# A change to a kernel

A Trainium2 kernel in raw Bass. Each change is traced through the code before it is run; then its result is given, and at the end why.

## The inputs

From the reference program:

~~~python
D_MODEL = 1024
BATCH = 1
SEQ = 256
DEPTH = 2
GRID_W = 64
CTX_LEN = 256
BLOCK = 128
EPS = 1e-6
ROPE_THETA = 10000.0
A_HEADS = 8
A_KV_HEADS = 2
A_HEAD_DIM = 128
A_Q = A_HEADS * A_HEAD_DIM
A_KV = A_KV_HEADS * A_HEAD_DIM
B_WIDTH = 512
B_CONV = 31
EVEN_IN = A_Q + 2 * A_KV + 2 * B_WIDTH
EVEN_OUT = A_Q + B_WIDTH
C_HEADS = 16
C_KV_HEADS = 2
C_HEAD_DIM = 64
C_WINDOW = 128
C_Q = C_HEADS * C_HEAD_DIM
C_KV = C_KV_HEADS * C_HEAD_DIM
D_INNER = 1024
D_HEAD_DIM = 64
D_HEADS = D_INNER // D_HEAD_DIM
D_STATE = 128
D_GROUPS = 2
D_CONV = 5
D_CHUNK = 128
D_XBC = D_INNER + 2 * D_GROUPS * D_STATE
ODD_CTX_LO = C_Q
ODD_CTX_HI = C_Q + 2 * C_KV + D_XBC + 2 * D_HEADS
ODD_IN = ODD_CTX_HI + D_INNER
ODD_OUT = C_Q + D_INNER
FFN_HIDDEN = -(-8 * D_MODEL // (3 * 256)) * 256
kernel_name = 'hybrid_prefix_diffusion_trunk'
~~~

The reference program's inputs, by name, type and shape:

~~~text
x: float32 [1, 256, 1024]
c: float32 [1, 1024]
ctx: float32 [1, 256, 1024]
c_ctx: float32 [1024]
mod_w: float32 [2, 1024, 6144]
mod_b: float32 [2, 6144]
norm1_g: float32 [2, 1024]
norm2_g: float32 [2, 1024]
ffn_w_in: float32 [2, 1024, 5632]
ffn_w_out: float32 [2, 2816, 1024]
ev_w_in: float32 [1, 1024, 2560]
ev_w_out: float32 [1, 1536, 1024]
ev_q_g: float32 [1, 128]
ev_k_g: float32 [1, 128]
ev_dw_w: float32 [1, 31, 512]
ev_dw_b: float32 [1, 512]
ev_cn_g: float32 [1, 512]
ev_cn_b: float32 [1, 512]
od_w_in: float32 [1, 1024, 3872]
od_w_out: float32 [1, 2048, 1024]
od_q_g: float32 [1, 64]
od_k_g: float32 [1, 64]
od_sink: float32 [1, 16]
od_conv_w: float32 [1, 5, 1536]
od_conv_b: float32 [1, 1536]
od_dt_bias: float32 [1, 2, 16]
od_A_log: float32 [1, 2, 16]
od_D: float32 [1, 16]
od_gnorm_g: float32 [1, 1024]
~~~

## The kernel

This version passes the check below. Parts that the changes do not touch are left out, as marked.

~~~python
import math
from contextlib import ExitStack
import numpy as np
import concourse.bass as bass
from concourse import mybir
F32 = mybir.dt.float32
F32R = mybir.dt.float32r
BF16 = mybir.dt.bfloat16
ALU = mybir.AluOpType
ACT = mybir.ActivationFunctionType
AX = mybir.AxisListType
P = 128
D = 1024
KD = D // P
LAT = 256
CTX = 256
T = LAT + CTX
TT = T // P
LT = LAT // P
# ... lines 20 to 27 left out
S_HEADS, S_HD, S_STATE, S_GROUPS, S_CONV = 16, 64, 128, 2, 5
S_INNER = S_HEADS * S_HD
XBC_T = (S_INNER + 2 * S_GROUPS * S_STATE) // P
FFN = 2816
HALF = (12, 10)
BC = 256
RAW_SLOTS = 4
# ... lines 35 to 92 left out
DWB, CNG, CNB, CVB, GNG, CVEC, AQG, AKG, CQG, CKG, CVW = 128, 132, 136, 140, 152, 160, 176, 177, 178, 179, 180
# ... lines 94 to 109 left out
def build_trunk(nc, a, out):
    with ExitStack() as ctx:
# ... lines 112 to 119 left out
        def region(size):
            start = place[0]
            place[0] += (size + 31) // 32 * 32
            assert place[0] <= base + room, (place[0], base + room)
            return start
        def view(name, shape, offset, dtype=F32):
            return nc.alloc_sbuf_tensor_at(name, [P] + list(shape), dtype, offset=offset)
        r_x, r_h, r_big = region(KD * T * 4), region(2 * KD * T * 4), region(2 * 12 * T * 4)
        r_raw, r_split = region(RAW_SLOTS * 8192), region(4 * 8192)
        r_const, r_misc = region(CONST_N * 4), region(29632)
        X = view("X", [KD, T], r_x)
# ... lines 131 to 142 left out
        vec = view("vec", [VEC_N], region(VEC_N * 4))
        cvec = view("cvec", [KD, 32], region(1024))
        mod = view("mod", [DEPTH, 48, 2], region(768))
        gain = view("gain", [4, KD, 2], region(256))
        rows = view("rows", [96], region(384))
        qsc = view("qsc", [TT, 16], region(256))
        r_sm = region(192)
# ... lines 150 to 157 stand in the diff
        vrow = view("vrow", [3, P], r_big)
        n_h = view("n_h", [4, T], r_misc)
        n_h0 = view("n_h0", [KD, T], r_misc)
# ... lines 161 to 191 left out
        stack = view("stack", [32], r_misc + 28672)
        dts = view("dts", [8, TT * 32], r_misc + 24576)
        dt_, da = dts[:, 6, :], dts[:, 7, :]
        XB = view("XB", [XBC_T, 2, LAT + S_CONV - 1], r_big)
        r_xc = r_big + 24960
        XC = view("XC", [10, T], r_xc)
# ... lines 198 to 222 stand in the diff
        f_gate = view("f_gate", [2, T], r_misc)
        f_h = view("f_h", [2, T], r_misc + 4096)
        otile = view("otile", [LT, D], r_h)
        def cst(name, lo=0, hi=None, p0=0, p1=P):
            s, n = CONST_COLS[name]
            return const[p0:p1, s + lo:s + (n if hi is None else hi)]
        acc = psum("acc", [P, 4, 512])
        pmod = psum("pmod", [P, 512])
        p5 = psum("p5", [P, 512])
        p67 = psum("p67", [P, 2, 512])
# ... lines 233 to 239 stand in the diff
                S[name] = sem(name)
            return S[name]
        raw_loaded = [s(f"raw_loaded{i}") for i in range(RAW_SLOTS)]
        hi_split, lo_split, block_done = s("hi_split"), s("lo_split"), s("block_done")
# ... lines 244 to 275 left out
        NW = lambda: sum(i[0] == "w" for i in stream)
        def add_ffn(l):
            FF.append((len(stream), NW()))
            for half, nt in enumerate(HALF):
                t0 = sum(HALF[:half])
# ... lines 281 to 298 left out
        C_OUT = NW()
# ... lines 300 to 302 left out
        stream += od_out_blocks[1:]
        add_ffn(1)
# ... lines 305 to 311 stand in the diff
        w_index = {r: n for n, r in enumerate(w_raw)}
        m_index = {r: n for n, r in enumerate(m_raw)}
        def raw_block(r, kt, cols=BC):
            return raw[:, r % RAW_SLOTS, 0:kt * cols].rearrange("p (k n) -> p k n", k=kt)
        def split_block(w, kt, cols=BC):
# ... lines 317 to 336 left out
        def _(sp):
            for t in range(0, TT, LT):
                src = (a["x"] if t < LT else a["ctx"])[0]
                sp.dma_start(xin[:, t:t + LT, :], src.rearrange("(t p) d -> p t d", p=P)).then_inc(s("x_loaded"), 16)
# ... lines 341 to 377 left out
            def load_ffn(l):
                r, w = FF[l]
                for half, nt in enumerate(HALF):
                    t0 = sum(HALF[:half])
# ... lines 382 to 430 left out
            sp.wait_ge(s("out_stored"), 16 * 2 * LT)
        def splitters(eng, kind):
            def split(w, it=None, parts=(0, 1)):
# ... lines 434 to 436 left out
                if kind == "hi":
                    eng.wait_ge(raw_loaded[r % RAW_SLOTS], at(16 * (r // RAW_SLOTS + 1), it, 16))
                    if w >= 2:
                        eng.wait_ge(block_done, at(w - 1, it, 4))
# ... lines 441 to 447 left out
                else:
                    for part in parts:
                        c0, c1 = ((0, 4 * cols), (4 * cols, n))[part]
                        eng.wait_ge(hi_split, at(2 * w + part + 1, it, 8))
                        nc.vector.tensor_tensor(w_lo[:, w % 2, c0:c1], raw[:, r % RAW_SLOTS, c0:c1],
                                                w_hi[:, w % 2, c0:c1].bitcast(F32), ALU.subtract).then_inc(lo_split, 1)
            return split
        def conv_C(i):
            if i < 10:
                return (XC[:, i, :].rearrange("p (s t) -> p s t", s=2), lambda tap: XB[:, i, :, tap:tap + LAT])
            return Cc[:, i - 10, :], lambda tap: XB[:, i, 0, tap:tap + LAT]
        LOW_DVE = (0, 1, 3, 5, 7)
# ... lines 460 to 466 stand in the diff
            return j + (j > 1)
        def cvw(tap, i):
# ... lines 469 to 496 left out
        def _(pool):
            step = Chain(pool, s("pool_step"))
            nc.gpsimd.memset(U[:, :, :, :], 0.0).then_inc(s("pads_A"), 1)
            for f in range(KD):
# ... lines 501 to 505 left out
                nc.gpsimd.tensor_tensor(Hlo[:, f, :], n_h0[:, f, :], Hhi[:, f, :].bitcast(F32), ALU.subtract)\
                    .then_inc(s("h_lo"), 1)
            pool.wait_ge(s("h_lo"), 3 * KD)
# ... lines 509 to 525 stand in the diff
            split = splitters(act, "hi")
            A = nc.scalar.activation
# ... lines 528 to 530 left out
            def square(n, f, t, updates=0):
# ... lines 532 to 537 left out
                A(n_sq[:, f % 2, 0:t], X[:, f, 0:t], ACT.Square).then_inc(s("sq_ready"), 1)
            for f in range(1, KD, 2):
                act.wait_ge(s("xT_done"), f + 1)
                A(X[:, f, :], acc[:, f % 4, :], ACT.Copy).then_inc(s("xT_act"), 1)
# ... lines 542 to 584 left out
            for n, (kind, _, _) in enumerate(blocksA):
# ... lines 586 to 603 left out
                if kind in ("k", "q"):
# ... lines 605 to 610 left out
                    A(QK[:, 2 * nk:2 * nk + 2, :], acc[:, lo:lo + 2, :], ACT.Copy,
                      scale=vec[:, g0:g0 + 1]).then_inc(read_act, 1)
# ... lines 613 to 617 left out
            A(qsc[:, :, :], p5[:, 0:P].rearrange("p (t h) -> p t h", t=TT)[:, :, 0:16], ACT.Sqrt, scale=1.0 / A_HD,
              bias=epsc[:, 0:1]).then_inc(s("qsc_root"), 1)
            def attention(layer, units, O_hi, tile_units, pr, prT, nk_of, qcol, at_end, sink=None, between=None):
# ... lines 621 to 625 left out
                def exp(u):
# ... lines 627 to 631 left out
                    A(pr[:, u % 3, c0 * P:T], sbank[u % 3][:, c0 * P:T], ACT.Exp, scale=qcol(u),
                      bias=sm[:, u % 3, 1:2], accum_out=sm[:, u % 3, 2:3]).then_inc(s("exp_done"), 1)
# ... lines 634 to 662 left out
            def conv_activation():
                split(A_OUT + 1)
                for n, i in enumerate(CONV_ORDER):
# ... lines 666 to 669 left out
                    step(A(yz[:, i % 2, :], yc[:, i, :], ACT.Silu, scale=vec[:, CNG + i:CNG + i + 1],
                           bias=vec[:, CNB + i:CNB + i + 1]))
# ... lines 672 to 722 left out
            nq = 0
# ... lines 724 to 731 left out
            for n, (kind, _, _) in enumerate(blocksC):
# ... lines 733 to 735 left out
                if n == 5:
# ... lines 737 to 740 left out
                    A(dts[:, 2, 0:32], ALOG, ACT.Exp).then_inc(s("spexp_ready"), 1)
# ... lines 742 to 751 left out
                act.wait_ge(block_done, w + n + 1)
                if kind == "x":
# ... lines 754 to 764 left out
                    else:
                        A(XB[:, 10:12, 0, 2:2 + LAT], acc[:, lo:lo + 2, 0:LAT], ACT.Copy).then_inc(read_act, 1)
                elif kind == "dt":
                    A(dtT[:, :], acc[:, lo, :], ACT.Copy).then_inc(read_act, 1)
                elif kind == "kv":
                    step(A(sqK, acc[:, lo, :].rearrange("p (s t) -> p s t", s=2), ACT.Square))
                    step(A(Kc[:, :], acc[:, lo, :], ACT.Copy, scale=vec[:, CKG:CKG + 1]))
                    A(vT[:, :], acc[:, lo + 1, :], ACT.Copy).then_inc(read_act, 1)
                elif kind == "q":
                    if nq >= 2:
                        act.wait_ge(s("aux_done"), 5 + nq)
                    step(A(sqQ[nq % 2], acc[:, lo:lo + 2, 0:LAT], ACT.Square))
                    A(Q[:, 2 * nq:2 * nq + 2, :], acc[:, lo:lo + 2, 0:LAT], ACT.Copy, scale=vec[:, CQG:CQG + 1])\
                        .then_inc(read_act, 1)
                    if nq == 0:
                        act.wait_ge(s("aux_done"), 6)
                        A(kroot, p5[:, :].rearrange("p (s t) -> p s t", s=2), ACT.Sqrt, scale=1.0 / C_HD, bias=epsc[:, 0:1])\
# ... lines 782 to 838 stand in the diff
                        act.wait_ge(s("yn_C"), f + 1)
                        A(mixC_hi[:, 8 + f, :], yN[:, f, :], ACT.Copy).then_inc(s("mixC_hi_done"), 1)
            def exp_pair(p):
# ... lines 842 to 845 left out
                for e in range(2):
                    h = 2 * tile + e
                    A(probC[:, p % 3, e, :], acc[:, 2 * (p % 2) + e, :], ACT.Exp, scale=qsc[:, t, h:h + 1],
                      bias=smC[:, p % 3, 1, e:e + 1], accum_out=smC[:, p % 3, 2, e:e + 1]).then_inc(s("expC_done"), 1)
                act.wait_ge(s("skC_ready"), p + 1)
                A(smC[:, p % 3, 3, :], smC[:, p % 3, 7, :], ACT.Exp).then_inc(s("sinkC_done"), 1)
            def out_hi_C(tile):
                act.wait_ge(s("pvC_done"), 2 * tile + 2)
                A(mixC_hi[:, tile, :], p5[:, 0:LAT], ACT.Copy).then_inc(s("o_hi"), 1)
            exp_pair(0)
            for p in range(PAIRS):
# ... lines 857 to 861 left out
                A(probTC[:, p % 2, :, :], p67[:, :, :], ACT.Copy).then_inc(s("pTC_copied"), 1)
# ... lines 863 to 870 left out
            act.wait_ge(s("oT_done1"), 4 * LT)
            A(otile[:, 1, 512:1024], OUT_BANK[1][1][:, :], ACT.Copy).then_inc(s("out_ready1"), 1)
        @block.vector
        def _(dve):
# ... lines 875 to 877 left out
            V_.memset(epsc[:, :], EPS).then_inc(s("cvec_zero"), 1)
# ... lines 879 to 883 left out
                    step(V_.tensor_tensor(both_parts[0:4, :], cst("ident", 0, 2, 0, 4), cst("ident", 2, 4, 0, 4), ALU.add))
# ... lines 885 to 1156 left out
            def conv_centre(u):
# ... lines 1158 to 1160 left out
                for i in {CONV_STATS + 3: (0, 1), CONV_STATS + 4: (2, 3)}.get(u, ()):
                    dve.wait_ge(s("mu_mm"), 1)
                    V_.scalar_tensor_tensor(out=yc[:, i, :], in0=pmod[:, :], scalar=-1.0 / B_WIDTH, in1=Y[:, i, :],
                                            op0=ALU.mult, op1=ALU.add).then_inc(s("yc_ready"), 1)
# ... lines 1165 to 1167 left out
            def conv_norm():
                split(A_OUT + 1)
                dve.wait_ge(s("lrs_spread"), 1)
                for i in CONV_ORDER:
                    V_.tensor_tensor(yc[:, i, :], yc[:, i, :], pmod[:, :], ALU.mult).then_inc(s("yn_ready"), 1)
                for n, i in enumerate(CONV_ORDER):
                    dve.wait_ge(s("mixA_hi"), n + 1)
                    V_.tensor_tensor(hid_lo[:, 8 + i, :], yz[:, i % 2, :], hid_hi[:, 8 + i, :].bitcast(F32),
                                     ALU.subtract).then_inc(s("mixA_lo"), 1)
            attention(0, hid_hi, hid_lo, prob, lambda u: (0, 4) if u % 4 < 2 else (2, 2),
                      lambda u: qsc[:, u % 4, u // 4:u // 4 + 1], conv_norm, between=conv_centre)
            def update(l, g0, pair, m, t, it=None, norm=0):
                for i in range(2):
                    if i and norm:
                        ins.then_inc(s("x_first"), 1)
                        dve.wait_ge(block_done, LAST[norm - 1])
# ... lines 1184 to 1193 left out
            def out_projection(w, l, t, first=0):
                for n, (pair, _) in enumerate(OUT_ORDER[l]):
                    if n >= first:
                        split(w + n + 1)
                    if n in (2, 3, 5):
                        dve.wait_ge(block_done, w + n + 1)
# ... lines 1200 to 1204 left out
            mod_copy(3)
            V_.tensor_copy(identB[:, :], cst("ident")).then_inc(s("maskB_ready"), 1)
# ... lines 1207 to 1212 stand in the diff
                hid = sum(HALF) // 2 * l
                for half, nt in enumerate(HALF):
                    R = FFN_READS[l][2 * half]
                    def up(w, q, it, pair, per, hi, lo):
                        split(w + q + 1, it)
                        dve.wait_ge(block_done, at(w + q + 1, it, 4))
# ... lines 1219 to 1223 left out
                        V_.tensor_tensor(lo, f_h[:, :, 0:t], hi.bitcast(F32), ALU.subtract).then_inc(s("hid_lo_done"), 1)
# ... lines 1225 to 1236 left out
                    if half == 0:
# ... lines 1238 to 1241 left out
                        with dve.Fori(0, 2) as it:
                            for q in range(4):
                                split(w + q + 2, it)
                                if q % 2:
                                    dve.wait_ge(block_done, at(w + q + 1, it, 4))
                                    update(l, G2, q // 2, 2 * (q // 2), t, it)
                    else:
                        for q in range(8):
# ... lines 1250 to 1254 left out
                            elif q % 2:
                                dve.wait_ge(block_done, w + q + 1)
                                update(l, G2, (q // 2) % 2, 2 * (q // 2), t)
                            if l == 1 and q == 6:
                                dve.wait_ge(s("oT_done0"), 4 * LT)
# ... lines 1260 to 1264 left out
            def softplus():
                dve.wait_ge(s("spexp_ready"), 1)
                DTR, e, z2, q, tmp = dts[:, 0, :], dts[:, 1, :], dts[:, 4, :], dts[:, 5, :], dts[:, 3, :]
                step(V_.tensor_scalar(tmp, e, 2.0, None, ALU.add))
# ... lines 1269 to 1272 left out
                for odd in (13, 11, 9, 7, 5, 3):
                    step(V_.scalar_tensor_tensor(out=q, in0=q, scalar=1.0 / odd, in1=z2, op0=ALU.add, op1=ALU.mult))
# ... lines 1275 to 1280 stand in the diff
                                        op1=ALU.mult).then_inc(s("da_ready"), 1)
# ... lines 1282 to 1288 stand in the diff
            def btok_copy(k):
                dve.wait_ge(s("bT_done"), k + 1)
                t = XS_TILES[2 * k]
                V_.tensor_copy(Btok[:, t:t + 2, :], (p6, p5)[k][:, :].rearrange("p (t n) -> p t n", t=2))\
                    .then_inc(s("btok_ready"), 1)
            def xw(n):
                t = SRC[n][0]
# ... lines 1296 to 1298 left out
                else:
                    dve.wait_ge(s("xs_act"), 4)
                    dve.wait_ge(s("xs_dve"), 4)
                    dve.wait_ge(s("xw_used"), n - 1)
                V_.tensor_tensor(XW[:, n % 2, :].rearrange("p (b h n) -> p b h n", b=4, h=4), by_head(XS[t]),
                                 head_cols(DW[:, n, :]), ALU.mult).then_inc(s("xw_ready"), 1)
# ... lines 1305 to 1322 left out
            for n, (kind, _, _) in enumerate(blocksC):
                if n:
                    split(w + n + 1)
                if n == 13:
                    dve.wait_ge(s("aux_done"), 10)
                    V_.tensor_copy(qrowC[:, 0:P], p7[0:16, 0:P])
                    V_.tensor_copy(qrowC[:, P:LAT], p7[32:48, 0:P]).then_inc(s("qrow_ready"), 1)
# ... lines 1330 to 1350 left out
                if n == 4:
                    dve.wait_ge(s("dtT_done"), 1)
                    dve.wait_ge(s("rows_loaded"), 64)
                    V_.tensor_tensor(dts[:, 0, :].rearrange("p (t h) -> p t h", t=TT),
                                     p7[:, 0:TT * 32].rearrange("p (t h) -> p t h", t=TT),
                                     DTB.unsqueeze(1).to_broadcast([P, TT, 32]), ALU.add).then_inc(s("dt_ready"), 1)
                if n == 7:
                    softplus()
                if n == 8:
                    conv_pair(5)
                    dve.wait_ge(s("aux_done"), 6)
# ... lines 1362 to 1368 left out
                        for e in range(2):
                            ins = V_.tensor_copy(K2[64 * e:64 * e + 64, g, :], Kc[64 * g:64 * g + 64, :])
# ... lines 1371 to 1376 stand in the diff
                    rope(Q[:, 2 * nq:2 * nq + 2, :], p6[:, :].rearrange("p (s t) -> p s t", s=2), ropeC, both(cst("cosC")),
# ... lines 1378 to 1413 stand in the diff
            def gate_y(b):
                dve.wait_ge(s("inter_mm"), 2 * b + 2)
                for i in range(2):
                    f = 2 * b + i
                    y = XC[:, f, 0:LAT]
# ... lines 1419 to 1440 stand in the diff
            def gated_norm(p):
                if p == 0:
                    dve.wait_ge(s("yrt_ready"), 1)
                    step(V_.reciprocal(yrs[:, :], yrs[:, :]))
                if p < 4:
                    for f in (2 * p, 2 * p + 1):
                        V_.scalar_tensor_tensor(out=yN[:, f, :], in0=XC[:, f, 0:LAT],
                                                scalar=vec[:, GNG + f:GNG + f + 1], in1=yrs[:, :], op0=ALU.mult,
                                                op1=ALU.mult).then_inc(s("yn_C"), 1)
                if 2 <= p < 6:
                    for f in (2 * p - 4, 2 * p - 3):
                        dve.wait_ge(s("mixC_hi_done"), f + 1)
                        V_.tensor_tensor(mixC_lo[:, 8 + f, :], yN[:, f, :], mixC_hi[:, 8 + f, :].bitcast(F32),
                                         ALU.subtract).then_inc(s("mixC_lo_done"), 1)
            def softmax_pairs(v, u):
# ... lines 1456 to 1471 left out
                if v is not None:
# ... lines 1473 to 1476 left out
                    V_.scalar_tensor_tensor(out=sv[:, 7, :], in0=sv[:, 5, :], scalar=-1.0, in1=SINK[:, heads2],
                                            op0=ALU.mult, op1=ALU.add).then_inc(s("skC_ready"), 1)
# ... lines 1479 to 1507 left out
        def _(pe):
            mm = nc.tensor.matmul
            ident = cst("ident")
            def T_(o, x, n=P):
                return nc.tensor.transpose(o, x, cst("ident", 0, n, 0, n))
# ... lines 1513 to 1591 left out
            def part_ready(w, part, it=None, per=0):
# ... lines 1593 to 1972 left out
            for n, (kind, _, _) in enumerate(blocksC):
# ... lines 1974 to 1983 left out
                elif kind == "dt":
# ... lines 1985 to 1992 left out
                    ins.then_inc(block_done, 1)
                elif n > 1:
# ... lines 1995 to 1997 left out
                    product([acc[:, lo + m, 0:t] for m in range(2)], w_h, w_l, H(t), KD,
                            upper=lambda: part_ready(w + n, 1)).then_inc(block_done, 1)
                if n == 3:
                    pe.wait_ge(read_act, C_READS[2][1])
                    pe.wait_ge(s("stack_ready"), 1)
# ... lines 2003 to 2009 left out
                if n == 8:
                    pe.wait_ge(s("mod_ready"), 5)
                    for t in range(TT):
                        ins = T_(pmod[:, t * P:(t + 1) * P], vT[:, t * P:(t + 1) * P])
                    ins.then_inc(s("vT_done"), 1)
                if n == 9:
# ... lines 2016 to 2027 stand in the diff
                    pe.wait_ge(s("ex_ready"), 1)
                    xs_turn(0)
# ... lines 2030 to 2053 left out
            for n in range(4):
                c, g = n // 2, n % 2
                ins = mm(pmod[:, n * P:(n + 1) * P], XC[:, 8 + g, c * P:(c + 1) * P], Cc[:, g, c * P:(c + 1) * P],
                         start=True, stop=True)
            ins.then_inc(s("cb_mm"), 1)
# ... lines 2059 to 2120 stand in the diff
                    pe.wait_ge(s("expC_done"), 2 * p - 2)
                for e in range(2):
                    rows_ = slice(64 * e, 64 * e + 64)
                    mm(acc[:, 2 * (p % 2) + e, :], Q[rows_, tile, t * P:(t + 1) * P], K2[rows_, tile // 4, :],
                       start=True, stop=False, skip_group_check=True)
# ... lines 2126 to 2138 left out
            def pv_pair(p):
# ... lines 2140 to 2143 left out
                for j in range(TT):
                    for e in range(2):
                        ins = mm(p5[64 * e:64 * e + 64, t * P:(t + 1) * P],
# ... lines 2147 to 2152 stand in the diff
                if p + 2 < PAIRS:
                    scores_pair(p + 2)
                for k in MOD_STEPS_C.get(p, ()):
# ... lines 2156 to 2165 left out
            ffn(1, LAT)
            out_turn(1)
SEG = [(b, c) for b in range(4) for c in range(2)]
# ... lines 2169 to 2179 stand in the diff
OUT_ORDER = ([(0, 0), (1, 0), (0, 1), (1, 1), (2, 0), (2, 1), (3, 0), (3, 1)],
             [(0, 1), (1, 1), (0, 0), (1, 0), (2, 1), (2, 0), (3, 1), (3, 0)])
CONV_ORDER = (2, 3, 0, 1)
# ... lines 2183 to 2206 left out
~~~

## The check

Each version is built for the chip and then run in the instruction-level simulator with its race detector on. The run must end, and the outputs must be finite and agree with the reference within bounds. A version can fail by a data race, a semaphore race, a deadlock, NaN or inf, wrong values, a read of memory that it has not written, or a refusal by the build. The simulator fills memory that was never written with NaN and refuses most reads of bytes that still belong to an earlier tile.

## Change 1, to the kernel above

~~~diff
--- before.py
+++ after.py
@@ -150,8 +150,8 @@
         sm, smC = view("sm", [3, 8], r_sm), view("smC", [3, 8, 2], r_sm)
         identB = view("identB", [P], region(256), BF16)
         maskB = view("maskB", [2, P], region(512), BF16)
-        ysum = view("ysum", [4], region(32))
-        epsc = view("epsc", [1], region(32))
+        small = view("small", [8], region(32))
+        ysum, epsc = small[:, 0:4], small[:, 4:5]
         DTB, ALOG, DSK, SINK = rows[:, 0:32], rows[:, 32:64], rows[:, 64:80], rows[:, 80:96]
         assert VEC_N == DWW + B_CONV * BT
         xin = view("xin", [TT, D], r_h)
@@ -198,25 +198,24 @@
         Cc = view("Cc", [S_GROUPS, LAT], r_xc + 10 * T * 4)
         HF = view("HF", [2, KD, T], r_h)
         XS = [HF[:, t // 2, 4 * (t % 2):4 * (t % 2) + 4, LAT:T] for t in range(TT)]
-        XDT = [[HF[:, c, 4 * d:4 * d + 4, 0:LAT] for d in range(2)] for c in range(LT)]
         state = view("state", [4, 2, 512], r_big)
         Btok = view("Btok", [TT, S_GROUPS * S_STATE], r_big + 12288)
         XW = view("XW", [2, S_INNER], r_big + 16384)
-        Cd = view("Cd", [4, 512], r_big + 16384)
         Dcol = view("Dcol", [KD], region(32))
         ysq = view("ysq", [2, LAT], r_misc + 24576 + 512)
         yN = view("yN", [KD, LAT], r_h + 20480)
         yrs = view("yrs", [LAT], r_h + 28672)
-        EX = view("EX", [8, 16], r_xc + 22528)
+        EX = view("EX", [14, 16], r_xc + 22528)
         DW = view("DW", [6, 16], r_xc + 22528 + 1024)
-        row_exp = X[0:16, 6:8, LAT:T]
-        row_store = nc.dram_tensor("row_store", (4, 16, P), F32).ap()
-        CD = [XC[:, 8, :], XC[:, 9, :]] + [Cd[:, i, :] for i in range(4)]
-        CB = X[:, :, LAT:LAT + P]
+        Xb = view("Xb", [KD, 2 * T], r_x, BF16)
+        rowF, rowG = Xb[:, 4, 2 * LAT:2 * T], Xb[:, 5, 2 * LAT:2 * T]
+        restF, restG = X[32:48, 6:8, LAT:T], X[0:16, 6:8, LAT:T]
+        sel = view("sel", [2, 16], region(64), BF16)
+        CB = X[:, 0:4, LAT:LAT + P]
         sqQ = [X[:, 2 * i:2 * i + 2, LAT:T] for i in range(2)]
         sqK = X[:, 4:6, LAT:T]
         kroot = X[:, 6:8, LAT:T]
-        qrowC = X[0:16, 4, LAT:T]
+        qrowC = X[0:16, 0, LAT:T]
         ropeC = modc[:, :].rearrange("p (s t) -> p s t", s=2)
         probC = view("probC", [3, 2, T], r_h)
         probTC = view("probTC", [2, 2, T], r_h + 12288)
@@ -233,7 +232,6 @@
         p6, p7 = p67[:, 0, :], p67[:, 1, :]
         sbank = [acc[:, 0, :], acc[:, 1, :], p7[:, :]]
         po = [p5, p6]
-        stbank = [acc[:, 0, :], acc[:, 1, :], acc[:, 2, :], acc[:, 3, :], p5[:, :], p6[:, :], pmod[:, :], p7[:, :]]
         S = {}
         def s(name):
             if name not in S:
@@ -305,7 +303,8 @@
         A_OUT = len(blocksA)
         LAST = (A_OUT + 8, C_IN, C_OUT + 8)
         idle = (C_OUT + 1) % 2 * 8192
-        rx = view("rx", [4, 512], r_split + idle)
+        from_w = view("from_w", [2, S_INNER], r_split + idle)
+        SCALED = {(0, 0): from_w[:, 0, :], (1, 0): from_w[:, 1, :], (1, 1): XW[:, 0, :], (0, 1): XW[:, 1, :]}
         seg = view("seg", [4, 512], r_split + 16384 + idle)
         w_raw = [r for r, i in enumerate(stream) if i[0] == "w"]
         m_raw = [r for r, i in enumerate(stream) if i[0] == "mod"]
@@ -460,7 +459,10 @@
         XS_BANK = (p5, pmod, p5, pmod, p7, p5, pmod, p7)
         ROT_BANK = (p6, p5)
         OUT_BANK = ((p5, p6), (p7, pmod))
-        RB = (p5, p6, p7)
+        RB = lambda q: (p5[:, :], p6, p7, acc[:, 3 if q < 12 else 1, :])[q % 4]
+        pssy = acc[:, 0, 0:LAT]
+        two = lambda x: x.rearrange("p (a n) -> p a n", a=2)
+        heads4 = lambda x: x.rearrange("p (h i) -> p h i", h=4)
         def xs_half(k):
             return XS[XS_TILES[k // 2]][:, 2 * (k % 2):2 * (k % 2) + 2, :]
         def x_block(j):
@@ -509,17 +511,8 @@
             nc.gpsimd.memset(XB[:, :, :, 0:2], 0.0).then_inc(s("pads_C"), 1)
             nc.gpsimd.memset(XB[:, :, :, 2 + LAT:4 + LAT], 0.0).then_inc(s("pads_C"), 1)
             pool.wait_ge(s("pads_C"), 2)
-            pool.wait_ge(block_done, C_OUT)
-            pool.wait_ge(s("da_ready"), 1)
-            for k, (b, c) in enumerate(SEG):
-                if k >= 2:
-                    pool.wait_ge(s("seg_mm"), k - 1)
-                for d in range(2):
-                    at_ = 32 * c + 16 * d + 4 * b
-                    nc.gpsimd.tensor_tensor(rx[:, (2 * k + d) % 4, :].rearrange("p (h i) -> p h i", h=4),
-                                            cst(("upto", "from")[d]).unsqueeze(1).to_broadcast([P, 4, P]),
-                                            dts[:, 7, at_:at_ + 4].unsqueeze(2).to_broadcast([P, 4, P]), ALU.mult)\
-                        .then_inc(s("rx_ready"), 1)
+            pool.wait_ge(s("aux_done"), 6)
+            nc.gpsimd.memset(X[:, 4:6, LAT:T], 0.0).then_inc(s("parts_zero"), 1)
         @block.scalar
         def _(act):
             step = Chain(act, s("act_step"))
@@ -782,57 +775,50 @@
                             .then_inc(s("krt_ready"), 1)
                         act.wait_ge(s("vT_done"), 1)
                         A(Vc[:, :, :], pmod[:, :].rearrange("p (t n) -> p t n", t=TT), ACT.Copy).then_inc(s("v_ready"), 1)
+                        act.wait_ge(s("da_ready"), 1)
+                        step(A(dts[:, 1, 0:64], dts[:, 1, 0:64], ACT.Ln))
+                        A(dts[:, 1, 0:64], dts[:, 1, 0:64], ACT.Copy, scale=-1.0).then_inc(s("lnd_ready"), 1)
                     if nq == 2:
                         act.wait_ge(s("cum_mm"), 1)
                         act.wait_ge(s("k2_ready"), 1)
-                        A(row_exp, p5[0:16, :].rearrange("p (a n) -> p a n", a=2), ACT.Exp).then_inc(s("row_exp_ready"), 1)
-                        A(EX[:, :, :], pmod[:, 0:128].rearrange("p (n h) -> p n h", n=8), ACT.Exp)\
+                        act.wait_ge(s("parts_zero"), 1)
+                        A(rowF[0:16, :], p5[0:16, :], ACT.Copy).then_inc(s("part_ready"), 1)
+                        A(rowG[32:48, :], p5[32:48, :], ACT.Copy).then_inc(s("part_ready"), 1)
+                        A(EX[:, :, :], pmod[:, 0:224].rearrange("p (n h) -> p n h", n=14), ACT.Exp)\
                             .then_inc(s("ex_ready"), 1)
-                        act.wait_ge(s("row_exp_ready"), 1)
-                        for c in range(2):
-                            act.dma_start(row_store[2 * c:2 * c + 2, :, :].rearrange("d h i -> h d i"),
-                                          row_exp[:, c, :].rearrange("h (d i) -> h d i", d=2)).then_inc(s("row_stored"), 16)
+                    if nq == 3:
+                        act.wait_ge(s("rest_ready"), 2)
+                        A(two(rowF[32:48, :]), restF, ACT.Copy).then_inc(s("part_ready"), 1)
+                        A(two(rowG[0:16, :]), restG, ACT.Copy).then_inc(s("part_ready"), 1)
                     nq += 1
                 elif kind == "z":
                     f = 2 * (n - 12)
                     A(Z[:, f:f + 2, :], acc[:, lo:lo + 2, 0:LAT], ACT.Silu).then_inc(read_act, 1)
-            def rows_out(q):
-                (b, c), d = SEG[q // 2], q % 2
-                act.dma_start(CD[q % 6], row_store[2 * c + d, 4 * b:4 * b + 4, :].rearrange("h i -> (h i)")
-                              .partition_broadcast(P)).then_inc(s(f"cd_loaded{q % 6}"), 16)
             act.wait_ge(s("qsc_copied"), 1)
             A(qsc[:, 0:LT, :], qsc[:, 0:LT, :], ACT.Sqrt, scale=1.0 / C_HD, bias=epsc[:, 0:1]).then_inc(s("qsc_root"), 1)
-            act.wait_ge(s("row_stored"), 32)
             act.wait_ge(s("cb_mm"), 1)
-            rows_out(0)
-            rows_out(1)
+            A(CB, pmod[:, :].rearrange("p (n i) -> p n i", n=4), ACT.Copy).then_inc(s("cb_ready"), 1)
             for k in range(4):
                 act.wait_ge(s("xw_used"), (2, 2, 5, 5)[k])
-                A(state[:, k // 2 * 2, k % 2, :], stbank[k // 2 * 4 + k % 2], ACT.Copy).then_inc(s("state_act"), 1)
-            act.wait_ge(s("xw_used"), 6)
+                A(state[:, k // 2 * 2, k % 2, :], (acc[:, 0, :], acc[:, 1, :], p5[:, :], p6)[k], ACT.Copy)\
+                    .then_inc(s("state_act"), 1)
             def square_y(b):
                 for f in (2 * b, 2 * b + 1):
                     act.wait_ge(s("yg_ready"), f + 1)
                     if f >= 2:
                         act.wait_ge(s("ssy_mm"), f - 1)
                     A(ysq[:, f % 2, :], XC[:, f, 0:LAT], ACT.Square).then_inc(s("ysq_ready"), 1)
-            for q in range(2, 6):
-                rows_out(q)
-            for k in range(8):
-                act.wait_ge(s("seg_mm"), k + 1)
-                if k >= 2:
-                    act.wait_ge(s("intra_mm"), k - 1)
-                A(seg[:, (2 * k + 1) % 4, :], RB[k % 3][:, :], ACT.Exp).then_inc(s("decay_ready"), 1)
-                if 1 <= k < 6:
-                    act.wait_ge(s("inter_mm"), k)
-                    for q in (2 * k + 4, 2 * k + 5):
-                        rows_out(q)
-                if k % 2 == 1 and k > 1:
-                    square_y(k // 2 - 1)
+            for q in range(16):
+                act.wait_ge(s("seg_mm"), q + 1)
+                if q >= 4:
+                    act.wait_ge(s("intra_mm"), q // 2 - 1)
+                A(seg[:, q % 4, :], RB(q), ACT.Exp).then_inc(s("decay_ready"), 1)
+                if q % 4 == 3 and q > 3:
+                    square_y(q // 4 - 1)
             A(sm[:, 0, 7:8], epsc[:, 0:1], ACT.Sqrt)
             square_y(3)
             act.wait_ge(s("ssy_mm"), KD)
-            A(yrs[:, :], pmod[:, 0:LAT], ACT.Sqrt, scale=1.0 / S_INNER, bias=epsc[:, 0:1]).then_inc(s("yrt_ready"), 1)
+            A(yrs[:, :], pssy, ACT.Sqrt, scale=1.0 / S_INNER, bias=epsc[:, 0:1]).then_inc(s("yrt_ready"), 1)
             def gated_hi(p):
                 if 1 <= p <= 4:
                     for f in (2 * p - 2, 2 * p - 1):
@@ -1207,6 +1193,9 @@
             step(V_.tensor_tensor(stack[:, :], cst("ident", 0, 32), cst("ident", 32, 64), ALU.add))
             step(V_.tensor_tensor(stack[:, :], stack[:, :], cst("ident", 64, 96), ALU.add))
             V_.tensor_tensor(stack[:, :], stack[:, :], cst("ident", 96, 128), ALU.add).then_inc(s("stack_ready"), 1)
+            dve.wait_ge(s("stack_ready"), 1)
+            V_.tensor_copy(sel[:, 0, :], stack[:, 0:16]).then_inc(s("maskB_ready"), 1)
+            V_.tensor_scalar(sel[:, 1, :], stack[:, 0:16], -1.0, None, ALU.mult).then_inc(s("maskB_ready"), 1)
             V_.tensor_copy(maskB[:, :, :], cst("mask").rearrange("p (t n) -> p t n", t=2)).then_inc(s("maskB_ready"), 1)
             def ffn(l, t):
                 w = FF[l][1]
@@ -1275,6 +1264,7 @@
                 step(V_.scalar_tensor_tensor(out=q, in0=q, scalar=1.0, in1=e, op0=ALU.add, op1=ALU.mult))
                 step(V_.tensor_scalar(tmp, DTR, 0.0, None, ALU.max))
                 step(V_.scalar_tensor_tensor(out=dt_, in0=q, scalar=2.0, in1=tmp, op0=ALU.mult, op1=ALU.add))
+                step(V_.tensor_scalar(dts[:, 1, 0:64], dts[:, 6, 0:64], 1e-37, None, ALU.max))
                 by_tile = lambda x: x.rearrange("p (t h) -> p t h", t=TT)
                 V_.scalar_tensor_tensor(out=by_tile(da), in0=by_tile(dt_), scalar=-1.0,
                                         in1=dts[:, 2, 0:32].unsqueeze(1).to_broadcast([P, TT, 32]), op0=ALU.mult,
@@ -1282,7 +1272,7 @@
             dt_of = lambda t, d: dts[:, 6, 32 * t + 16 * d:32 * t + 16 * d + 16]
             by_head = lambda x: x.rearrange("p b (h n) -> p b h n", n=S_HD)
             head_cols = lambda x: x.rearrange("p (b h) -> p b h", b=4).unsqueeze(3).to_broadcast([P, 4, 4, S_HD])
-            SRC = ((2, 0, 0), (3, 0, 1), (0, 0, 6), (2, 1, 2), (3, 1, 3), (1, 1, 7))
+            SRC = ((2, 0, 2), (3, 0, 3), (0, 0, 0), (2, 1, 6), (3, 1, 7), (1, 1, 5))
             def xs_copy(k):
                 dve.wait_ge(s("xsT_done"), k + 1)
                 V_.tensor_copy(xs_half(k), XS_BANK[k][:, :].rearrange("p (b n) -> p b n", b=2)).then_inc(s("xs_dve"), 1)
@@ -1371,6 +1361,14 @@
                     ins.then_inc(s("k2_ready"), 1)
                 if n in (1, 3, 4, 5, 6):
                     conv_pair((1, 3, 4, 5, 6).index(n))
+                if n == 11:
+                    dve.wait_ge(s("part_ready"), 2)
+                    V_.tensor_tensor(restF, two(p5[0:16, :]), two(rowF[0:16, :]), ALU.subtract).then_inc(s("rest_ready"), 1)
+                    V_.tensor_tensor(restG, two(p5[32:48, :]), two(rowG[32:48, :]), ALU.subtract).then_inc(s("rest_ready"), 1)
+                if n == 12:
+                    dve.wait_ge(s("part_ready"), 4)
+                    V_.tensor_tensor(two(rowF[64:80, :]), restF, two(rowF[32:48, :]), ALU.subtract).then_inc(s("rows_ready"), 1)
+                    V_.tensor_tensor(two(rowG[64:80, :]), restG, two(rowG[0:16, :]), ALU.subtract).then_inc(s("rows_ready"), 1)
                 if 9 <= n <= 12:
                     nq = n - 9
                     dve.wait_ge(s("aux_done"), 7 + nq)
@@ -1378,36 +1376,34 @@
                          both(cst("sinC")))
             dve.wait_ge(s("bT_done"), 2)
             btok_copy(1)
-            dve.wait_ge(s("cb_mm"), 1)
-            dve.wait_ge(s("row_stored"), 32)
-            pcb = pmod[:, :].rearrange("p (n i) -> p n i", n=4)
-            for d, tri in ((0, "upto"), (1, "from")):
-                V_.tensor_tensor(CB[:, 4 * d:4 * d + 4, :], pcb, cst(tri).unsqueeze(1).to_broadcast([P, 4, P]),
-                                 ALU.mult).then_inc(s("cb_ready"), 1)
-            def xdt(c, d):
-                V_.tensor_tensor(by_head(XDT[c][d]), by_head(XS[c]), head_cols(dt_of(c, d)), ALU.mult)\
-                    .then_inc(s("xdt_ready"), 1)
             def join(k, used):
                 dve.wait_ge(s("state_act"), 2 * k)
                 dve.wait_ge(s("xw_used"), used)
                 to, frm = state[:, 2 * k - 1, :, :], state[:, 2 * k - 2, :, :]
                 step(V_.tensor_tensor(to.rearrange("p g (h n) -> p (g h) n", n=S_HD),
                                       frm.rearrange("p g (h n) -> p (g h) n", n=S_HD),
-                                      EX[:, 3 + k, :].unsqueeze(2).to_broadcast([P, S_HEADS, S_HD]), ALU.mult))
+                                      EX[:, 7 + k, :].unsqueeze(2).to_broadcast([P, S_HEADS, S_HD]), ALU.mult))
                 for g in range(2):
                     ins = V_.tensor_tensor(state[:, 2 * k - 1, g, :], state[:, 2 * k - 1, g, :],
-                                           stbank[4 * k - 2 + g], ALU.add)
+                                           (acc[:, 2, :], acc[:, 3, :], pmod[:, :], p7)[2 * k - 2 + g], ALU.add)
                 ins.then_inc(s("state_dve"), 1)
+            def scaled(n):
+                c, d = CHUNKS[n]
+                dve.wait_ge(s("across_mm"), n + 1)
+                V_.tensor_tensor(SCALED[c, d].rearrange("p (h n) -> p h n", n=S_HD),
+                                 acc[:, 2 * (n % 2):2 * (n % 2) + 2, :].rearrange("p a (h n) -> p (a h) n", n=S_HD),
+                                 EX[:, 10 + 2 * d + c, :].unsqueeze(2).to_broadcast([P, S_HEADS, S_HD]), ALU.mult)\
+                    .then_inc(s("scaled_ready"), 1)
             xw(2)
-            xdt(0, 0)
             xw(3)
-            xdt(0, 1)
             xw(4)
             join(1, 3)
+            scaled(0)
             xw(5)
-            xdt(1, 0)
-            xdt(1, 1)
+            scaled(1)
             join(2, 6)
+            scaled(2)
+            scaled(3)
             dve.wait_ge(s("qsc_root"), 2)
             step(V_.reciprocal(qsc[:, 0:LT, :], qsc[:, 0:LT, :]))
             step(V_.tensor_scalar(qsc[:, 0:LT, :], qsc[:, 0:LT, :], C_HD ** -0.5, None, ALU.mult))
@@ -1419,22 +1415,14 @@
                     step(V_.scalar_tensor_tensor(out=y, in0=y, scalar=Dcol[:, f:f + 1],
                                                  in1=acc[:, b, i * LAT:(i + 1) * LAT], op0=ALU.mult, op1=ALU.add))
                     V_.tensor_tensor(y, y, Z[:, f, :], ALU.mult).then_inc(s("yg_ready"), 1)
-            heads4 = lambda x: x.rearrange("p (h i) -> p h i", h=4)
+            dve.wait_ge(s("cb_ready"), 1)
             for k, (b, c) in enumerate(SEG):
-                dve.wait_ge(s("decay_ready"), k + 1)
-                both_ways = heads4(seg[:, (2 * k + 1) % 4, :])
-                for d in range(2):
-                    if d:
-                        dve.wait_ge(s("m_ready"), 2 * k + 1)
-                    V_.tensor_tensor(heads4(seg[:, (2 * k + d) % 4, :]), both_ways,
-                                     CB[:, 4 * d + 2 * c + b // 2, :].unsqueeze(1).to_broadcast([P, 4, P]), ALU.mult)\
-                        .then_inc(s("m_ready"), 1)
-                for d in range(2):
-                    q = 2 * k + d
-                    dve.wait_ge(s(f"cd_loaded{q % 6}"), 16 * (q // 6 + 1))
-                    V_.tensor_tensor(heads4(CD[q % 6]), heads4(CD[q % 6]),
-                                     Cc[:, b // 2, c * P:(c + 1) * P].unsqueeze(1).to_broadcast([P, 4, P]), ALU.mult)\
-                        .then_inc(s("cd_ready"), 1)
+                dve.wait_ge(s("decay_ready"), 2 * k + 2)
+                there, back = seg[:, 2 * k % 4, :], seg[:, (2 * k + 1) % 4, :]
+                step(V_.tensor_tensor(there, there, back, ALU.add))
+                V_.tensor_tensor(heads4(there), heads4(there),
+                                 CB[:, 2 * c + b // 2, :].unsqueeze(1).to_broadcast([P, 4, P]), ALU.mult)\
+                    .then_inc(s("m_ready"), 1)
                 if k % 2 == 0 and k:
                     gate_y(k // 2 - 1)
             gate_y(3)
@@ -2016,12 +2004,17 @@
                     pe.wait_ge(s("da_ready"), 1)
                     pe.wait_ge(s("v_ready"), 1)
                     da_of = lambda t, d: dts[:, 7, 32 * t + 16 * d:32 * t + 16 * d + 16]
+                    pe.wait_ge(s("lnd_ready"), 1)
                     for n_, (c, d) in enumerate(ROWS):
-                        mm(p5[0:16, n_ * P:(n_ + 1) * P], da_of(c, d), cst(("upto", "from")[d]), start=True, stop=True)
-                    for k, parts in enumerate(CUM):
-                        for i, (tri, t, d) in enumerate(parts):
-                            ins = mm(pmod[:, 16 * k:16 * k + 16], cst(tri), da_of(t, d), start=(i == 0),
-                                     stop=(i == len(parts) - 1))
+                        cols, here = slice(n_ * P, (n_ + 1) * P), 32 * c + 16 * d
+                        for p0 in (0, 32):
+                            mm(p5[p0:p0 + 32, cols], dts[:, 7, here:here + 32], cst(("upto", "from")[d]), start=True,
+                               stop=p0 == 0)
+                        mm(p5[32:64, cols], dts[:, 1, here:here + 32], cst("ident"), start=False, stop=True)
+                    by_tile = dts[:, 7, :].rearrange("p (t d h) -> p t d h", t=TT, d=2)
+                    for i, (tri, k, t0, t1, d, start, stop) in enumerate(CUM):
+                        ins = mm(pmod[:, 16 * k:16 * (k + t1 - t0)].rearrange("p (t h) -> p t h", h=16), cst(tri),
+                                 by_tile[:, t0:t1, d, :], start=start, stop=stop, skip_group_check=True)
                     ins.then_inc(s("cum_mm"), 1)
                 if n == 12:
                     pe.wait_ge(s("krt_ready"), 2)
@@ -2059,62 +2052,81 @@
             pe.wait_ge(read_act, after_C_in["act"])
             pe.wait_ge(read_dve, after_C_in["dve"])
             pe.wait_ge(s("btok_ready"), 2)
+            def across(n):
+                c, d = CHUNKS[n]
+                for g in range(2):
+                    ins = mm(acc[:, 2 * (n % 2) + g, :], Cc[:, g, c * P:(c + 1) * P], state[:, SEG_STATE[c, d], g, :],
+                             start=True, stop=True)
+                ins.then_inc(s("across_mm"), 1)
+            def decays(q):
+                (b, c), d = SEG[q // 2], q % 2
+                if q >= 4:
+                    pe.wait_ge(s("decay_ready"), q - 3)
+                if q == 15:
+                    pe.wait_ge(s("yg_ready"), 4)
+                n = 2 * c + d
+                mm(heads4(RB(q)), identB[:, :], maskB[:, 1 - d, :].unsqueeze(1).to_broadcast([P, 4, P]), start=True, stop=False)
+                mm(heads4(RB(q)), rowG[0:80, n * P:(n + 1) * P], sel[0:80, 1, 4 * b:4 * b + 4].unsqueeze(2).to_broadcast([80, 4, P]),
+                   start=False, stop=False)
+                for h in range(4):
+                    ins = mm(RB(q)[:, h * P:(h + 1) * P], sel[0:80, 0, 4 * b + h:4 * b + h + 1].to_broadcast([80, P]),
+                             rowF[0:80, n * P:(n + 1) * P], start=False, stop=h == 3)
+                ins.then_inc(s("seg_mm"), 1)
+            banks = [(acc[:, 0, :], acc[:, 1, :]), (acc[:, 2, :], acc[:, 3, :]), (p5[:, :], p6), (pmod[:, :], p7)]
             for n, (t, k, first, last) in enumerate(((2, 0, 1, 0), (3, 0, 0, 1), (0, 1, 1, 1), (2, 2, 1, 0), (3, 2, 0, 1),
                                                      (1, 3, 1, 1))):
                 pe.wait_ge(s("xw_ready"), n + 1)
                 if n == 5:
-                    pe.wait_ge(s("cb_ready"), 2)
+                    pe.wait_ge(s("cb_ready"), 1)
                     pe.wait_ge(s("xs_act"), 4)
                 for g in range(2):
-                    ins = mm(stbank[2 * k + g], Btok[:, t, g * P:(g + 1) * P], XW[:, n % 2, g * 512:(g + 1) * 512],
+                    ins = mm(banks[k][g], Btok[:, t, g * P:(g + 1) * P], XW[:, n % 2, g * 512:(g + 1) * 512],
                              start=bool(first), stop=bool(last))
                 ins.then_inc(s("xw_used"), 1)
-            def decays(k):
-                if k >= 3:
-                    pe.wait_ge(s("decay_ready"), k - 2)
-                for d in range(2):
-                    pe.wait_ge(s("rx_ready"), 2 * k + d + 1)
-                    ins = mm(RB[k % 3][:, :], cst(("after", "before")[d]), rx[:, (2 * k + d) % 4, :], start=(d == 0),
-                             stop=(d == 1))
-                ins.then_inc(s("seg_mm"), 1)
+                if n == 3:
+                    pe.wait_ge(s("state_act"), 2)
+                    across(0)
+            pe.wait_ge(s("state_dve"), 1)
+            across(1)
+            pe.wait_ge(s("state_act"), 4)
+            pe.wait_ge(s("rows_ready"), 2)
+            pe.wait_ge(s("maskB_ready"), 4)
+            decays(0)
+            decays(1)
+            pe.wait_ge(s("scaled_ready"), 1)
+            across(2)
+            pe.wait_ge(s("state_dve"), 2)
+            pe.wait_ge(s("scaled_ready"), 2)
+            across(3)
+            decays(2)
+            pe.wait_ge(s("scaled_ready"), 4)
+            decays(3)
             def sum_y(b):
                 for f in (2 * b, 2 * b + 1):
                     pe.wait_ge(s("ysq_ready"), f + 1)
-                    mm(pmod[:, 0:LAT], cst("ones"), ysq[:, f % 2, :], start=(f == 0), stop=(f == KD - 1))\
+                    mm(pssy, cst("ones"), ysq[:, f % 2, :], start=(f == 0), stop=(f == KD - 1))\
                         .then_inc(s("ssy_mm"), 1)
-            pe.wait_ge(s("state_act"), 4)
-            decays(0)
-            decays(1)
-            pe.wait_ge(s("state_dve"), 2)
-            decays(2)
             for k, (b, c) in enumerate(SEG):
-                if k < 2:
-                    pe.wait_ge(s("xdt_ready"), 2 * k + 2)
-                outs = [acc[64 * (h % 2):64 * (h % 2) + 64, b, h // 2 * LAT + c * P:h // 2 * LAT + (c + 1) * P]
-                        for h in range(4)]
+                pe.wait_ge(s("m_ready"), k + 1)
+                for h in range(4):
+                    ins = mm(acc[64 * (h % 2):64 * (h % 2) + 64, b, h // 2 * LAT + c * P:h // 2 * LAT + (c + 1) * P],
+                             XS[c][:, b, h * S_HD:(h + 1) * S_HD], seg[:, 2 * k % 4, h * P:(h + 1) * P],
+                             start=(c == 0 and h < 2), stop=False, skip_group_check=True)
+                ins.then_inc(s("intra_mm"), 1)
+                for q in (2 * k + 4, 2 * k + 5):
+                    if q < 16:
+                        decays(q)
                 for d in range(2):
-                    pe.wait_ge(s("m_ready"), 2 * k + d + 1)
-                    for h in range(4):
-                        ins = mm(outs[h], XDT[c][d][:, b, h * S_HD:(h + 1) * S_HD],
-                                 seg[:, (2 * k + d) % 4, h * P:(h + 1) * P],
-                                 start=(c == 0 and d == 0 and h < 2), stop=False, skip_group_check=True)
-                ins.then_inc(s("intra_mm"), 1)
-                if k + 3 < 8:
-                    decays(k + 3)
-                for d in range(2):
-                    pe.wait_ge(s("cd_ready"), 2 * k + d + 1)
-                    for h in range(4):
-                        hh = 4 * (b % 2) + h
-                        ins = mm(outs[h], state[:, SEG_STATE[(c, d)], b // 2, hh * S_HD:(hh + 1) * S_HD],
-                                 CD[(2 * k + d) % 6][:, h * P:(h + 1) * P], start=False, stop=(c == 1 and d == 1),
-                                 skip_group_check=True)
+                    for i in range(2):
+                        ins = mm(acc[:, b, i * LAT + c * P:i * LAT + (c + 1) * P],
+                                 SCALED[c, d][:, (2 * b + i) * P:(2 * b + i + 1) * P], cst("ident"), start=False,
+                                 stop=(c == 1 and d == 1), skip_group_check=True)
                 ins.then_inc(s("inter_mm"), 1)
                 if k % 2 == 1 and k > 1:
                     sum_y(k // 2 - 1)
             sum_y(3)
             pe.wait_ge(s("k2_ready"), 1)
             pe.wait_ge(s("yg_ready"), KD)
-            pe.wait_ge(s("maskB_ready"), 2)
             def scores_pair(p):
                 tile, t = p // 2, p % 2
                 if p >= 2:
@@ -2147,6 +2159,7 @@
                                  Vc[:, j, tile // 4 * C_HD:(tile // 4 + 1) * C_HD], probTC[:, p % 2, e, j * P:(j + 1) * P],
                                  start=(j == 0), stop=(j == TT - 1))
                 ins.then_inc(s("pvC_done"), 1)
+            pe.wait_ge(s("yrt_ready"), 1)
             scores_pair(0)
             scores_pair(1)
             for p in range(PAIRS):
@@ -2169,11 +2182,12 @@
 SEG_STATE = {(0, 0): 0, (1, 0): 1, (1, 1): 2, (0, 1): 3}
 ROWS = [(c, d) for c in range(2) for d in range(2)]
 XS_TILES = (2, 3, 0, 1)
+CHUNKS = ((0, 0), (1, 0), (1, 1), (0, 1))
 CUM = [
-    (("after", 2, 0), ("ones", 3, 0)), (("after", 3, 0),),
-    (("before", 2, 1),), (("before", 3, 1), ("ones", 2, 1)),
-    (("ones", 0, 0),), (("ones", 1, 1),),
-    (("after", 0, 0),), (("before", 1, 1),),
+    ("after", 0, 0, 4, 0, True, False), ("ones", 2, 3, 4, 0, False, True),
+    ("before", 4, 0, 4, 1, True, False), ("ones", 7, 2, 3, 1, False, True),
+    ("ones", 8, 0, 1, 0, True, True), ("ones", 9, 1, 2, 1, True, True),
+    ("upto", 10, 0, 2, 0, True, True), ("from", 12, 0, 2, 1, True, True),
 ]
 TAPS = ((0, 0), (0, 0), (4, 9), (5, 10), (4, 10), (5, 14), (5, 7), (4, 5), (4, 3), (3, 6))
 CONV_STATS = 22
~~~

### Trace

1. The diff, in order.
 - Views: `ysum` and `epsc` share `small`. `XDT`, `Cd`, `CD`, `row_exp` and `row_store` go. `EX` grows to 14 rows. `rowF`/`rowG` (bf16) lie over X[:,4] and X[:,5], `restF`/`restG` over X[:,6:8]. `sel` is new, `CB` has 4 rows, `qrowC` moves to X row 0.
 - `stbank` goes; `rx` becomes `from_w`; `SCALED` is added; `RB(q)` has four banks; `pssy` is acc bank 0.
 - Pool: the `rx` loop becomes one memset (`parts_zero`).
 - ACT: adds -ln dt (`lnd_ready`), row parts (`part_ready`), the `CB` copy and 16 exps. DMAs go.
 - DVE: adds `sel`, the clamp, rest subtractions (`rest_ready`, `rows_ready`) and `scaled`; a shorter SEG loop.
 - PE: new rows in p5, new `CUM` in pmod, `across`, `decays`, identity matmuls, and a `yrt_ready` wait.

2. Space and views. `EX` takes 14*16*4 = 896 bytes, below `DW` at +1024. `from_w` takes 8192 bytes, as `rx` did. Regions change by -32 and +64, a net 32 bytes; the total cannot be formed. X[:,4,LAT:T] is 256 fp32, so `Xb[:,4,2*LAT:2*T]` is 512 bf16: four rows of 128. These agree.

3. Are partitions 0:80 of the row buffers all written before PE reads them? Pool clears X[:,4:6,LAT:T] after `aux_done` 6, the count ACT awaits before using the K sums. ACT waits for `parts_zero`, then fills rowF[0:16] and rowG[32:48]. DVE produces the rests, ACT rowF[32:48] and rowG[0:16], DVE the [64:80] parts. PE waits for `rows_ready` 2. Gaps hold zero. Every two-SBUF-input subtraction starts both inputs in one quadrant (32 and 32, or 0 and 0); the first two have one PSUM input. This closes.

4. `CUM` by hand: "after" fills pmod columns 0..63, and ones*tile 3 is added to slot 2 before the next start clears bank bits. "before" and slot 7 go likewise. Slots 8, 9, 10..13 are single. `EX[7+k]` gives 8, 9; `EX[10+2d+c]` gives 10..13; `SRC` uses 2, 3, 0, 6, 7, 5. All match. For c=1, d=1 the row operand is columns 48:80; only its first 16 output rows are consumed.

5. The decay: out[j,i] = mask - G_j + F_i, with G = cum - ln dt, so dt enters through the exponent. `sel` has ones where p%32 = h, which sums three bf16 parts. All operands of this accumulation are bf16. The orientation of `maskB[1-d]` depends on a constant that is left out. `maskB_ready` counts identB, two for sel, and mask: 4, the awaited number.

6. State phase. across(0) overwrites acc 0, 1 after `state_act` 2; across(1) overwrites acc 2, 3 after `state_dve` 1; across(2) waits `scaled_ready` 1; across(3) waits `state_dve` 2 and `scaled_ready` 2. decays(0), (1) on p5, p6 follow `state_act` 4; decays(2) on p7 follows join(2); decays(3) on acc 3 follows `scaled_ready` 4. DVE order xw(4), join(1), scaled(0), xw(5), scaled(1), join(2) meets PE's order without a cycle. XW is overwritten by scaled(2) only after `xw_used` 6. from_w is first written after `across_mm` 1, behind PE's C blocks.

7. SEG loop. k=0: `m_ready` 1 needs `decay_ready` 2; then decays 4, 5 need 1, 2. k=3: decays(11) takes acc 3, whose exp precedes `decay_ready` 14 and hence `m_ready` 7, before block b=3 begins. k=5: decays(15) takes acc 1 after `yg_ready` 4, made by gate_y(1) at DVE k=4, which needs `inter_mm` 4. The last trip issues no decays. No cycle.

8. Does `pssy` collide with DVE's read of the other half of bank 0? sum_y(0) runs at PE k=3 after `m_ready` 4. DVE ran gate_y(0) at k=2, and the accumulator read sits in `step(...)`, so it has completed before the k=3 product. scores_pair(0) later waits for `yrt_ready`. Closed.

9. X reuse: `qrowC` at row 0 follows `aux_done` 10; `CB` overwrites it after `qsc_copied` and `cb_mm`. `restF` replaces kroot after `part_ready` 2, which follows `k2_ready`. Closed.

10. Who still reads p5 when PE next writes it? Formerly ACT's `row_exp` read of p5 preceded the EX read on ACT, so `ex_ready` released both p5 and pmod. Now DVE also reads p5: at n == 11, `V_.tensor_tensor(restF, two(p5[0:16, :]), ...)` and the p5[32:48] one, after `part_ready` 2. PE at n == 12 has `pe.wait_ge(s("krt_ready"), 2)`, `pe.wait_ge(s("ex_ready"), 1)`, then `xs_turn(0)`, and `XS_BANK[0]` is p5. `ex_ready` follows `part_ready` 2 on ACT, the same event that merely starts the DVE reads.

11. Do other waits order it? `rest_ready` is awaited only by ACT at nq == 3. `rows_ready` is awaited by PE only after the state matmuls. Block 12's weight split is issued by DVE at the head of n = 11 (`split(w + n + 1)`), before the rests. Block 12 reuses the accumulators of block 10, whose `read_act` comes before the part copies. The K root is made at nq == 0; the other count of `krt_ready` is not shown, but DVE's K work stands at n == 8, before the rests.

12. The hidden part is the body of `xs_turn` and the place of the q auxiliary step. If the step for nq = 3 stands before `xs_turn(0)` and awaits DVE's rope at n = 11, it would cover the reads. No printed line does so. The Trainium skill's PSUM page says a PE write meeting a VectorE read in one bank and quadrant is a collision the hardware does not arbitrate, so a semaphore must guard it.

13. Weighing: arithmetic, slots, counts and the later bank hand-offs hold. The open place is the DVE read of p5 at n == 11 against PE's xs transpose into p5 at n == 12: the old guard `ex_ready` no longer covers the last reader. The forecast is an unordered access in PSUM, with the left-out q step as the main doubt.

Verdict before the run: it fails with a data race (chance of passing: 42 in 100).

### Result

The version read memory that it had not written, or went out of bounds.

~~~text
RuntimeError: Attempt to read data for sbuf tensor Xb_123 (id: 81) accessed memory that's potentially conflicting with
  - X_49 (line 126, 
~~~

## Trying a fix

The message refuses a read through Xb_123 (id: 81) because bytes in it belong to X_49, allocated at line 126; the rest is cut. `Xb` lies over `X` at `r_x`. The change clears the row buffers through `X[:, 4:6, LAT:T]`, then writes only partitions 0:16, 32:48 and 64:80 through `rowF` and `rowG`. In `decays` PE reads 0:80 through `Xb`, so partitions 16:32 and 48:64 still belong to `X`; this is likely the refused read. Trace step 3 counted the zeros but not their owner. The repair here writes the zeros through `Xb`; shrinking the matmuls to the rows of one part would drop the three-part sum. `restF` and `restG` are written and read through `X`. The late reads of p5 in trace steps 10 and 11 have no printed guard, so PE also awaits `rest_ready` 2.

~~~diff
--- before.py
+++ after.py
@@ -513,5 +513,6 @@
             pool.wait_ge(s("pads_C"), 2)
             pool.wait_ge(s("aux_done"), 6)
-            nc.gpsimd.memset(X[:, 4:6, LAT:T], 0.0).then_inc(s("parts_zero"), 1)
+            nc.gpsimd.memset(rowF[:, :], 0.0).then_inc(s("parts_zero"), 1)
+            nc.gpsimd.memset(rowG[:, :], 0.0).then_inc(s("parts_zero"), 1)
         @block.scalar
         def _(act):
@@ -782,5 +783,5 @@
                         act.wait_ge(s("cum_mm"), 1)
                         act.wait_ge(s("k2_ready"), 1)
-                        act.wait_ge(s("parts_zero"), 1)
+                        act.wait_ge(s("parts_zero"), 2)
                         A(rowF[0:16, :], p5[0:16, :], ACT.Copy).then_inc(s("part_ready"), 1)
                         A(rowG[32:48, :], p5[32:48, :], ACT.Copy).then_inc(s("part_ready"), 1)
@@ -2020,4 +2021,5 @@
                     pe.wait_ge(s("krt_ready"), 2)
                     pe.wait_ge(s("ex_ready"), 1)
+                    pe.wait_ge(s("rest_ready"), 2)
                     xs_turn(0)
                     xs_turn(1)
~~~

The two memsets cover the same bytes as the old one, and `parts_zero` reaches 2 before ACT writes the parts, so every byte that PE reads through `Xb` was last written through it. The wait for `rest_ready` 2 closes no visible cycle: DVE makes it at n == 11 from ACT's work at nq == 2, behind no printed wait on PE's later work. The left-out mask orientation and a fault hidden by this early stop remain the main doubts. Chance of passing: 77 in 100.

The patched version passed the check.

The run confirms that zeros written under `Xb` satisfy the check; the patched version was not run on a chip. The bytes and zeros stay as they were, so this part only quiets the check. The wait for `rest_ready` 2 is a guess at left-out lines: no run tested it alone, the message names no p5 fault, and it may be more order than needed.

## Why change 1 failed

The deciding rule comes from the stated check: it refuses most reads of bytes that still belong to an earlier tile, whatever value they hold. Before the change the printed fp32 views of these bytes (`sqK`, `qrowC` and `CB`) were slices of `X` itself, and no printed second tensor lay over them. A chip sees addresses, and zero has the same bits in both dtypes, so by the code only the checker objects to this read.

The trace in hindsight. Step 3 went wrong at "This closes": "Gaps hold zero" is true, but the step asked only whether the bytes had a value and not under which name. The printed memset on `X`, the view `Xb` at `r_x` and the operands `rowF[0:80, ...]` showed it together. Step 2 had already matched the two ranges and could have raised the alias.

Steps 10 to 13 forecast a PSUM race between DVE's reads of p5 at `n == 11` and `xs_turn(0)`. The first run stopped on another fault and the patched version has a wait there. The printed lines name no wait that orders it; the left-out q step of step 12 may.

Step 4's remark that c=1, d=1 reads columns 48:80 is right. Step 2's "-32 and +64" agrees with the merged `region(32)` and the new `region(64)`.

To carry over. When a change lays a second tensor over an existing buffer, whether or not the dtype differs, check for every read through the new tensor that all its bytes, padding partitions included, were last written through that tensor or a slice of it.
